# A change to a kernel

A Trainium2 kernel in raw Bass. Each change is traced through the code before it is run; then its result is given, and at the end why.

## The inputs

From the reference program:

~~~python
D_MODEL = 1024
BATCH = 1
SEQ = 256
DEPTH = 2
DEC_BATCH = 8
DEC_SEQ = 8
PAST_LEN = 2048
PAGE_SIZE = 128
D_MIX = D_MODEL
D_A = D_MIX // 2
N_A = 64
H_A = D_A // N_A
D_B = D_MIX - D_A
H_B = 4
DK_B = D_B // H_B
R_W = 64
R_A = 64
R_G = 128
RWKV_COLS = 3 * D_A + R_W + R_A + R_G
MLSTM_COLS = 4 * D_B + 2 * H_B
IN_COLS = RWKV_COLS + MLSTM_COLS
RWKV_SPLITS = [D_A, 2 * D_A, 3 * D_A, 3 * D_A + R_W, 3 * D_A + R_W + R_A]
MLSTM_SPLITS = [2 * D_B, 3 * D_B, 4 * D_B, 4 * D_B + H_B]
CONV_W = 4
CHUNK = 64
D_FF = 2816
ALPHA = (2.0 * DEPTH) ** 0.25
BETA = (8.0 * DEPTH) ** -0.25
LN_EPS = 1e-5
GN_EPS = 64e-5
MH_EPS = 1e-6
kernel_name = 'hymba_rwkv7_mlstm_macaron_deepnorm_step'
~~~

The reference program's inputs, by name, type and shape:

~~~text
x_prompt: float32 [1, 256, 1024]
x_sample: float32 [8, 8, 1024]
state_shift: float32 [2, 8, 1792]
state_wkv: float32 [2, 8, 8, 64, 64]
state_conv: float32 [2, 8, 3, 1024]
state_C: float32 [2, 8, 4, 128, 128]
state_n: float32 [2, 8, 4, 128]
state_m: float32 [2, 8, 4]
ffn1_wg: float32 [2, 1024, 2816]
ffn1_wu: float32 [2, 1024, 2816]
ffn1_wd: float32 [2, 2816, 1024]
ln1_g: float32 [2, 1024]
ln1_b: float32 [2, 1024]
w_in: float32 [2, 1024, 3848]
mu_shift: float32 [2, 1792]
w0: float32 [2, 512]
w2: float32 [2, 64, 512]
a0: float32 [2, 512]
a2: float32 [2, 64, 512]
g2: float32 [2, 128, 512]
k_k: float32 [2, 512]
k_a: float32 [2, 512]
r_k: float32 [2, 8, 64]
gn_g: float32 [2, 512]
gn_b: float32 [2, 512]
conv_w: float32 [2, 4, 1024]
conv_b: float32 [2, 1024]
i_bias: float32 [2, 4]
f_bias: float32 [2, 4]
mh_g: float32 [2, 512]
w_out: float32 [2, 1024, 1024]
ln2_g: float32 [2, 1024]
ln2_b: float32 [2, 1024]
ffn2_wg: float32 [2, 1024, 2816]
ffn2_wu: float32 [2, 1024, 2816]
ffn2_wd: float32 [2, 2816, 1024]
ln3_g: float32 [2, 1024]
ln3_b: float32 [2, 1024]
~~~

## The kernel

This version passes the check below. Parts that the changes do not touch are left out, as marked.

~~~python
import math
from contextlib import ExitStack
import concourse.bass as bass
from concourse import mybir
ALU = mybir.AluOpType
ACT = mybir.ActivationFunctionType
F32 = mybir.dt.float32
F32R = mybir.dt.float32r
AX_X = mybir.AxisListType.X
P = 128
NEG = -1e30
E_HALF = math.exp(-0.5)
class Signal:
    def __init__(self, sem, n, head=0):
        self.sem, self.n, self.head = sem, n, head
    def by(self, L, k):
        return L * self.n + (self.head + k)
def hymba_kernel(nc, I, O):
    DEPTH, DM, FF = I["ffn1_wg"].shape
    TP = I["x_prompt"].shape[1]
    SB, ST, _ = I["x_sample"].shape
    TS = SB * ST
    T = TP + TS
    HA, NA = I["state_wkv"].shape[2:4]
# ... lines 25 to 28 left out
    ALPHA = (2.0 * DEPTH) ** 0.25
# ... lines 30 to 32 left out
    KT = DM // P
    NFF = FF // P
    CH = 64
    NPC = TP // CH
    NCH = NPC + 1
    NJ = DA // P
    NRW = 3 * NJ + 2
    NQK = 2 * DB // P
    NIN = NQK + 2 * HB + NRW
    RCOLS = I["mu_shift"].shape[1]
    GCOL = RCOLS + 4 * DB
    LEAD = CW - 1
    SEG = LEAD + ST
    S0C = LEAD + TP
    W = S0C + SB * SEG
# ... lines 48 to 50 left out
    RS = 4
# ... lines 52 to 54 left out
    WI = U1 + FFN
    WO = WI + NIN
    U2 = WO + KT
    NPOS = U2 + FFN
    LOOK = 3
# ... lines 60 to 66 left out
    with ExitStack() as ctx:
# ... lines 68 to 80 left out
        spare = sb("spare", [P, 2 * KT * T])
        z = sb("z", [P, KT, T])
        ident = sb("ident", [P, P])
# ... lines 84 to 89 left out
        bmask = sb("bmask", [P, SB])
# ... lines 91 to 112 left out
        def area(at, *dims, rows=P, of=scratch):
            n = math.prod(dims)
            assert at + n <= of.shape[1], (at, dims)
            v = of[0:rows, at:at + n]
            if len(dims) == 1:
                return v
            names = " ".join(f"d{i}" for i in range(len(dims)))
            return v.rearrange(f"p ({names}) -> p {names}", **{f"d{i}": d for i, d in enumerate(dims)})
# ... lines 121 to 130 left out
        zflat = z[:, :, :].rearrange("p a b -> p (a b)")
# ... lines 132 to 149 left out
        ar = area(5384, NJ, NCH, 2, CH)
        bk = area(7944, NJ, NCH, 2, CH)
# ... lines 152 to 157 left out
        e2 = area(4 * T, NJ, T, of=zflat)
        pq_wide = area(16584, NQK - 1, W)
        pq_last = area(0, 1, W, of=zflat)
        pq = [pq_wide[:, n, :] for n in range(NQK - 1)] + [pq_last[:, 0, :]]
        NCQ = 3
        cq = [area((1 + i) * W, W, of=zflat) for i in range(NCQ)]
        scores = area(21064, NCH, NJ, 2, 2, CH)
        uv = area(16584, NCH, NJ, 2, CH)
        bkh = area(0, NJ, NCH, 2, CH, of=spare)
# ... lines 167 to 173 stand in the diff
        state = area(9224, 2, NJ, NA)
        sdec = area(9736, NJ, NA)
        rsb = area(9992, NJ, NA)
        ysq = area(10248, NJ, NA)
        rsb_s = area(20168, NJ, NA)
        ctail = area(9224, 2 * DB, rows=LEAD * (SB + 1))
        kt = area(0, NTT, HB, DK, of=ring)
        va = area(1536, NTT, HB, DK + 1, of=ring)
        rexp = area(3084, HB * P, of=ring)
        wexp = area(3596, HB, P, of=ring)
        num = area(4108, NTT, HB, DK + 1, of=ring)
        tail = area(6144, RCOLS, rows=SB + 1, of=ring)
        wkv_rows = area(6144, SB, NJ, NA, of=ring)
# ... lines 187 to 190 left out
        inter = area(27720, 36)
        hsq = area(0, 2 * HB * DK, of=spare)
        vmask = [area(1536, SB, DK, rows=TS, of=spare), area(15304, SB, DK, rows=TS)]
# ... lines 194 to 201 stand in the diff
        pwkv_out = area(7432, NJ, NA)
        ya = area(21064, NJ, T)
        PART = [slice(q * CH, (q + 1) * CH) for q in range(2)]
        bank = [ctx.enter_context(nc.psum_tensor(f"bank{i}", [P, 512], F32)) for i in range(8)]
        raw_in = [signal(f"raw_in{s}", 0) for s in range(RS)]
# ... lines 207 to 295 left out
        NLV = [6] * NPC + [3]
        NSTEP = sum(NLV)
        t1_mm = signal("t1_mm", NSTEP - NCH)
        t1_ready = signal("t1_ready", NSTEP)
        x_mm = signal("x_mm", NSTEP)
        x_copied = signal("x_copied", NSTEP)
# ... lines 302 to 313 left out
        y_ready = signal("y_ready", NPC)
        rs_ready = signal("rs_ready", 1)
        us_ready = signal("us_ready", 2)
        ys_ready = signal("ys_ready", 1)
        s_mm = signal("s_mm", NPC)
        s_ready = signal("s_ready", NPC)
        memory_terms = signal("memory_terms", NJ)
# ... lines 321 to 349 left out
        def bcast(ap, dim, n):
            sh = list(ap.shape)
            sh[dim] = n
            return ap.broadcast_to(sh)
# ... lines 354 to 361 left out
        def heads4(b, at=0):
# ... lines 363 to 510 left out
        def side(pe, L, k):
# ... lines 512 to 516 left out
            if k < VALUES:
                for i, n in enumerate(range(4 * k, min(4 * k + 4, NRW))):
                    last = pe.transpose(b[0:SB + 1, i * P:(i + 1) * P], tails[:, n, :], ident[:, :])
            elif k < KEYS:
                c = k - VALUES
                for j in range(NJ):
                    for q, part in enumerate(PART):
                        last = pe.matmul(b[PART[1 - q], j * CH:(j + 1) * CH],
                                         rm[part, 2 * NJ + j, c * CH:(c + 1) * CH], ident[part, part],
                                         start=True, stop=True)
            elif k < RVS:
# ... lines 528 to 530 left out
                for j in range(NJ):
                    for kind in range(2):
                        last = pe.matmul(b[PART[q ^ kind], j * NA:(j + 1) * NA], bkh[PART[q], j, c, kind, :],
                                         ident[PART[q], PART[q]], start=True, stop=True)
# ... lines 535 to 543 stand in the diff
                    last = pe.transpose(b[0:LEAD * (SB + 1), i * P:(i + 1) * P],
                                        ends[:, 4 * (k - ENDS) + i, :, :].rearrange("p s j -> p (s j)"), ident[:, :])
            else:
                if k == MEMS:
                    pe.wait_ge(wkv_in.sem, wkv_in.by(L, 16))
                for i in range(2):
                    for j in range(NJ):
                        for part in PART:
                            at = (i * NJ + j) * NA
                            last = pe.matmul(b[part, at:at + NA], wkv_rows[part, 2 * (k - MEMS) + i, j, :],
# ... lines 554 to 590 stand in the diff
                pe.wait_ge(ab_ready.sem, ab_ready.by(L, 1))
            if c < 2:
                pe.wait_ge(out_ready.sem, out_ready.by(L, NIN - NRW - 2 + 2 * c))
            else:
                pe.wait_ge(score_ready.sem, score_ready.by(L, 2 * c - 2))
            for j in range(NJ):
                for q, part in enumerate(PART):
                    for kind in range(2):
                        mm = pe.matmul(bank[score_bank(c) + q][PART[q ^ kind], j * P:(j + 1) * P],
                                       bk[part, j, c, kind, :], ar[part, j, c, :, :].rearrange("p s t -> p (s t)"),
# ... lines 601 to 605 left out
        def own_part_of_y(pe, out, c):
            for j in range(NJ):
                for q, part in enumerate(PART):
                    last = pe.matmul(out[part, j * NA:(j + 1) * NA], scores[:, c, j, q, 1, :], uv[:, c, j, q, :],
                                     start=(j == 0), stop=False, skip_group_check=True)
            return last
        def samples_memory_products(pe, L):
            pe.wait_ge(side_copied.sem, side_copied.by(L, NSIDE))
            sums = bank[3][:, :].rearrange("p (j s t) -> p j s t", j=NJ, s=2)
            for j in range(NJ):
                for b in range(SB):
                    for q, part in enumerate(PART):
                        last = pe.matmul(sums[part, j, :, b * ST:(b + 1) * ST], s0[part, b, j, :],
                                         ar[part, j, NPC, :, b * ST:(b + 1) * ST], start=True, stop=True)
            last.then_inc(samples_mm.sem, 1)
# ... lines 621 to 635 stand in the diff
            pe.wait_ge(us_ready.sem, us_ready.by(L, 2))
            own_part_of_y(pe, bank[3], NPC)
            for j in range(NJ):
                for part in PART:
                    last = pe.matmul(bank[3][part, j * NA:(j + 1) * NA], s0sum[part, j, 1, :], ident[part, part],
                                     start=False, stop=True, skip_group_check=True)
            last.then_inc(samples_mm.sem, 1)
        def samples_memory_after(pe, L, j):
            if j == 0:
                pe.wait_ge(left_done.sem, left_done.by(L, NLEFT))
            pe.wait_ge(memory_terms.sem, memory_terms.by(L, j + 1))
            for q, part in enumerate(PART):
                pe.matmul(bank[4 + j][part, :], uv[:, NPC, j, q, :], bktm[j][q], start=True, stop=False,
                          skip_group_check=True)
            for b in range(SB):
                for q, part in enumerate(PART):
                    last = pe.matmul(bank[4 + j][part, b * NA:(b + 1) * NA], s0[part, b, j, :],
                                     decay[part, b, j, :], start=False, stop=(b == SB - 1), skip_group_check=True)
            last.then_inc(ss_mm.sem, 1)
        def recurrence(pe, L):
            for c in range(NPC):
                if c == 0:
                    pe.wait_ge(x_copied.sem, x_copied.by(L, NSTEP))
                    pe.wait_ge(side_copied.sem, side_copied.by(L, ENDS))
                    rhs = yr[:, slot(0), :, :]
# ... lines 661 to 668 stand in the diff
                        samples_memory_products(pe, L)
                    if c == 2:
                        samples_u(pe, L)
                    if c == 3:
                        samples_memory_after(pe, L, 0)
# ... lines 674 to 681 stand in the diff
                    side(pe, L, NSIDE - 1)
                    left_over(pe, L, NLEFT - 2)
                if c == 1:
# ... lines 685 to 691 left out
                for j in range(NJ):
                    for q, part in enumerate(PART):
                        last = pe.matmul(bank[0][part, (NJ + j) * NA:(NJ + j + 1) * NA], bkt[c][:, j, q, :],
                                         uv[:, c, j, q, :], start=True, stop=True)
                last.then_inc(s_mm.sem, 1)
                if c:
                    pe.wait_ge(y_ready.sem, y_ready.by(L, c))
                last = own_part_of_y(pe, bank[2], c)
                if c:
                    for j in range(NJ):
                        for part in PART:
                            last = pe.matmul(bank[2][part, j * NA:(j + 1) * NA], ar[part, j, c, 1, :],
# ... lines 704 to 707 left out
            pe.wait_ge(y_ready.sem, y_ready.by(L, NPC))
            for half, chunks_ in enumerate(((NPC, 0, 1, 2), (3,))):
                pe.wait_ge(yn_ready.sem, yn_ready.by(L, half + 1))
# ... lines 711 to 722 left out
        def tensor_mixers(pe, L):
# ... lines 724 to 735 left out
            pe.wait_ge(score_ready.sem, score_ready.by(L, 2 * NCH))
# ... lines 737 to 823 left out
        def copy_gate_columns(act, L):
            act.wait_ge(cols_turned.sem, cols_turned.by(L, 1))
            act.activation(n0[:, :, :], bank[4][:, 64:64 + SB * HB].rearrange("p (b h) -> p b h", b=SB), ACT.Copy)
            for n in range(NTT):
                rows = TT[n][1]
                src = bank[4][0:rows, n * 3 * HB:(n + 1) * 3 * HB].rearrange("p (q h) -> p q h", q=3)
# ... lines 830 to 839 left out
        def copy_values(act, L, n):
            rows = TT[n][1]
            act.wait_ge(kv_turned.sem, kv_turned.by(L, NTT + n + 1))
            act.activation(va[0:rows, n, :, 0:DK], bank[(7, 4, 5)[n]][0:rows, :].rearrange("p (h d) -> p h d", h=HB),
                           ACT.Copy).then_inc(kv_ready.sem, 1)
# ... lines 845 to 857 left out
        def copy_nums(act, L, n):
# ... lines 859 to 862 left out
            act.activation(num[0:rows, n, 3, :], bank[5][0:rows, 0:DK + 1], ACT.Copy).then_inc(num_ready.sem, 1)
# ... lines 864 to 869 left out
        def copy_side(act, L, k):
            act.wait_ge(side_mm.sem, side_mm.by(L, k + 1))
            b = bank[7]
            if k < VALUES:
                n = min(512, RCOLS - k * 512)
                last = act.activation(tail[:, k * 512:k * 512 + n], b[0:SB + 1, 0:n], ACT.Copy)
            elif k < KEYS:
                for q in range(2):
                    rows = PART[1 - q]
                    last = act.activation(uv[rows, k - VALUES, :, q, :], heads4(b)[rows], ACT.Copy)
            elif k < RVS:
                c, q = (k - KEYS) // 2, (k - KEYS) % 2
                last = act.activation(bkt[c][:, :, q, :], heads4(b), ACT.Copy)
            elif k < ENDS:
                chunks_ = RV[k - RVS]
                last = act.activation(yr[:, slot(chunks_[0]):slot(chunks_[-1]) + 1, :, :].rearrange(
                    "p c j v -> p (c j v)"), b[:, 0:len(chunks_) * NJ * NA], ACT.Copy)
            elif k < MEMS:
                i = k - ENDS
                last = act.activation(ctail[:, i * 512:(i + 1) * 512], b[0:LEAD * (SB + 1), :], ACT.Copy)
            else:
                i = k - MEMS
                last = act.activation(s0[:, 2 * i:2 * i + 2, :, :].rearrange("p b j v -> p (b j v)"), b[:, :],
                                      ACT.Copy)
            last.then_inc(side_copied.sem, 1)
# ... lines 895 to 903 stand in the diff
                    act.wait_ge(samples_mm.sem, samples_mm.by(L, 1))
                    act.activation(s0sum[:, :, :, :].rearrange("p j s t -> p (j s t)"), bank[3][:, :],
                                   ACT.Copy).then_inc(s0sum_ready.sem, 1)
                act.wait_ge(u_mm.sem, u_mm.by(L, c + 1))
                act.activation(uv[PART[1], c, :, 1, :], heads4(bank[1])[PART[1]], ACT.Copy).then_inc(u_ready.sem, 1)
                if c == 0:
                    copy_side(act, L, NSIDE - 1)
                if c == 2:
                    act.wait_ge(samples_mm.sem, samples_mm.by(L, 3))
                    act.activation(uv[PART[1], NPC, :, 1, :], heads4(bank[3])[PART[1]],
                                   ACT.Copy).then_inc(us_ready.sem, 1)
                act.wait_ge(y_mm.sem, y_mm.by(L, c + 1))
                act.activation(yr[:, slot(c), :, :], heads4(bank[2]), ACT.Copy).then_inc(y_ready.sem, 1)
                if c == 2:
                    act.wait_ge(samples_mm.sem, samples_mm.by(L, 4))
                    act.activation(yr[:, slot(NPC), :, :], heads4(bank[3]), ACT.Copy).then_inc(ys_ready.sem, 1)
                    act.wait_ge(left_done.sem, left_done.by(L, NLEFT))
                    act.activation(xh[:, NJ:KT, :], og[:, :, :], ACT.Copy).then_inc(yb_hi.sem, 1)
                    for n in range(LOOK):
                        split_hi(WO + n)
            for part in range(2):
                cols_ = slice(0, NPC * NJ) if part == 0 else slice(NPC * NJ, NCH * NJ)
                act.wait_ge(gvar_ready.sem, gvar_ready.by(L, part + 1))
                act.activation(gnst[:, 1, cols_], gnst[:, 1, cols_], ACT.Sqrt).then_inc(gsd_ready.sem, 1)
            for j in range(NJ):
                act.wait_ge(ss_mm.sem, ss_mm.by(L, j + 1))
                act.activation(wkv_out[:, :, j, :], bank[4 + j][:, :].rearrange("p (b k) -> p b k", b=SB),
                               ACT.Copy).then_inc(sw_ready.sem, 1)
            act.wait_ge(ss_mm.sem, ss_mm.by(L, NJ + 1))
            act.activation(pwkv_out[:, :, :], heads4(bank[4]), ACT.Copy).then_inc(sw_ready.sem, 1)
            for j in range(NJ):
                act.wait_ge(ya_ready.sem, ya_ready.by(L, j + 1))
                act.activation(xh[:, j, :], ya[:, j, :], ACT.Copy).then_inc(ya_hi.sem, 1)
# ... lines 937 to 964 left out
        def level_mask(lv):
            return bcast(lvmask[:, lv, :].rearrange("p (o t) -> p o t", o=1), 1, NJ)
# ... lines 967 to 989 left out
        def gate_sums(dve, L):
            tt, stt, ts = dve.tensor_tensor, dve.scalar_tensor_tensor, dve.tensor_scalar
# ... lines 992 to 1083 left out
        def conv(dve, L, n):
# ... lines 1085 to 1088 left out
            for j in range(CW):
                w = vec[:, V_CW + j * NQK + n:V_CW + j * NQK + n + 1]
                src = pq[n][:, j:j + W - LEAD]
# ... lines 1092 to 1105 left out
        def own_queries(dve, L, h):
            if h >= 2:
                dve.wait_ge(qm_used.sem, qm_used.by(L, h - 1))
            own = qm[h % 2].rearrange("p (b s) -> p b s", b=SB)[:, :, 0:ST]
# ... lines 1110 to 1150 left out
        def head_means(dve, L, g):
            rows, tiles, n, stat, heads, wide = head_views(g)
            tt, stt, ts = dve.tensor_tensor, dve.scalar_tensor_tensor, dve.tensor_scalar
# ... lines 1154 to 1168 left out
        def head_spreads(dve, L, g):
            rows, tiles, n, stat, heads, wide = head_views(g)
            tt, stt = dve.tensor_tensor, dve.scalar_tensor_tensor
# ... lines 1172 to 1191 left out
        def left_over_done(dve, L, u):
# ... lines 1193 to 1195 left out
            if kind == "C":
                h, half = i // 2, i % 2
# ... lines 1198 to 1224 left out
        def head_spread(dve, i):
            y = yr[:, i, :, :]
            mu, var_ = (gnst[:, k, i * NJ:(i + 1) * NJ] for k in range(2))
            dve.tensor_reduce(mu, y, AX_X, ALU.add)
            dve.drain()
            dve.tensor_scalar(mu, mu, 1.0 / NA, None, ALU.mult)
            dve.drain()
            dve.tensor_tensor(y, y, bcast(mu.rearrange("p (n o) -> p n o", o=1), 2, NA), ALU.subtract)
            dve.drain()
            dve.tensor_tensor(ysq[:, :, :], y, y, ALU.mult)
            dve.drain()
            dve.tensor_reduce(var_, ysq[:, :, :], AX_X, ALU.add)
            dve.drain()
            return dve.tensor_scalar(var_, var_, 1.0 / NA, GN_EPS, ALU.mult, ALU.add)
        def vector_recurrence(dve, L, split_lo):
            tt, stt = dve.tensor_tensor, dve.scalar_tensor_tensor
            for c in range(NPC):
                if c:
                    dve.wait_ge(r_mm.sem, r_mm.by(L, c))
                    tt(rsb[:, :, :], heads4(bank[0]), yr[:, slot(c), :, :], ALU.add).then_inc(r_ready.sem, 1)
                dve.wait_ge(u_mm.sem, u_mm.by(L, c + 1))
                dve.tensor_copy(uv[PART[0], c, :, 0, :], heads4(bank[1])[PART[0]]).then_inc(u_ready.sem, 1)
# ... lines 1247 to 1252 stand in the diff
                    last = dve.tensor_copy(state[:, 1, :, :], heads4(bank[0], 1))
                else:
                    last = tt(state[:, (c + 1) % 2, :, :], sdec[:, :, :], heads4(bank[0], 1), ALU.add)
                last.then_inc(s_ready.sem, 1)
                if c + 1 < NPC:
                    dve.drain()
                    tt(sdec[:, :, :], state[:, (c + 1) % 2, :, :],
                       bcast(dlast[:, :, c + 1:c + 2], 2, NA), ALU.mult)
# ... lines 1261 to 1264 left out
                if c == 1:
                    left_over_done(dve, L, NLEFT - 1)
                    dve.wait_ge(y_ready.sem, y_ready.by(L, 1))
                    head_spread(dve, slot(0))
# ... lines 1269 to 1287 stand in the diff
                dve.reciprocal(sd, sd)
# ... lines 1289 to 1294 stand in the diff
            for j in range(NJ):
                dve.drain()
                stt(out=ya[:, j, :], in0=ya[:, j, :], scalar=col(V_GB, j), in1=gg[:, j, :], op0=ALU.add,
# ... lines 1298 to 1304 left out
        def vector_mixers(dve, L, split_lo):
            tt = dve.tensor_tensor
            for c in range(NCH + 1):
                if c < NCH:
                    tri = scmask[:, 0 if c < NPC else 1, :, :].rearrange("p (o s) t -> p o (s t)", o=1)
                    for q in range(2):
                        dve.wait_ge(score_mm.sem, score_mm.by(L, 2 * c + q + 1))
                        tt(scores[:, c, :, q, :, :].rearrange("p j s t -> p j (s t)"),
                           bank[score_bank(c) + q][:, :].rearrange("p (j s) -> p j s", j=NJ), bcast(tri, 1, NJ),
                           ALU.mult).then_inc(score_ready.sem, 1)
                if c == 0:
                    dve.memset(va[:, :, :, DK:DK + 1], 1.0)
# ... lines 1317 to 1323 stand in the diff
                    tile_logs(dve, L, LOGS_AT.index(n))
                dve.wait_ge(t1_mm.sem, t1_mm.by(L, n - NCH + 1))
                tt(t1[:, c, :, :], heads4(bank[n % 2]), level_mask(lv), ALU.mult).then_inc(t1_ready.sem, 1)
                if n in PRODUCTS_AT:
                    tile_products(dve, L, PRODUCTS_AT.index(n))
                if n in ADDED_AT:
                    memory_added(dve, L, ADDED_AT.index(n))
                if n in QUERIES_AT:
                    own_queries(dve, L, 2 + QUERIES_AT.index(n))
                if n == INTER_AT:
                    inter_sums(dve, L)
                if n in MEANS_AT:
                    head_means(dve, L, MEANS_AT.index(n))
                if n in SPREADS_AT:
                    head_spreads(dve, L, SPREADS_AT.index(n))
# ... lines 1339 to 1343 left out
            vector_recurrence(dve, L, split_lo)
# ... lines 1345 to 1432 left out
        def start_layer(pool, L):
            at = 0
            lay = lambda w: w[bass.ds(L, 1)]
            for name, n in (("mu_shift", NRW), ("w0", NJ), ("a0", NJ), ("k_k", NJ), ("k_a", NJ), ("r_k", NJ),
                            ("gn_g", NJ), ("gn_b", NJ), ("mh_g", NJ), ("conv_b", NQK), ("conv_w", CW * NQK)):
                w = lay(I[name])
                if name == "r_k":
                    src = w.rearrange("l (j h) n -> (l j) (h n)", h=2)
                elif name == "conv_w":
                    src = w.rearrange("l c (n p) -> (l c n) p", p=P)
                else:
                    src = w.rearrange("l (n p) -> (l n) p", p=P)
                pool.dma_start(vrow1[at:at + n, :], src).then_inc(vrows_in.sem, 16)
                at += n
            assert at == NV1
            for i, name in enumerate(("ln1_g", "ln1_b", "ln2_g", "ln2_b", "ln3_g", "ln3_b")):
# ... lines 1449 to 1454 left out
        def load_small_weights(pool, L):
# ... lines 1456 to 1459 left out
            for q, at in enumerate((0, 32)):
                src = lay(I["w_in"])[:, :, GCOL + q * HB:GCOL + (q + 1) * HB].rearrange(
                    "l (k p) n -> p (l k) n", p=P)
                dma(gatew[:, :, at:at + HB], src).then_inc(gatew_in.sem, 16)
            for q, name in enumerate(("i_bias", "f_bias")):
# ... lines 1465 to 1468 left out
        def masked_values(pool, L, h):
            values = va[0:TS, 2, h, 0:DK].rearrange("t (o e) -> t o e", o=1)
            own = bmask[0:TS, :].rearrange("t (b o) -> t b o", o=1)
# ... lines 1472 to 1484 stand in the diff
            dma = pool.dma_start
            carry(pool)
            dma(lim[:, 8:8 + SB], lay(I["state_m"]).rearrange("l b h -> h (l b)"),
                allow_slow_non_contiguous=True).then_inc(m_in.sem, 16)
# ... lines 1489 to 1495 left out
            for c in range(NCH):
                pool.wait_ge(score_ready.sem, score_ready.by(L, 2 * c + 2))
                for q, part in enumerate(PART):
                    one = bcast(id64[part, :].rearrange("p (o t) -> p o t", o=1), 1, NJ)
                    last = pool.tensor_tensor(ati[part, c, :, :], scores[part, c, :, q, 0, :], one, ALU.add)
# ... lines 1501 to 1504 left out
            pool.tensor_tensor(two(bkh[:, :, 0:NPC, :, :]), two(bk[:, :, 0:NPC, :, :]),
                               bcast(dlast[:, :, 0:NPC].rearrange("p j (c o) -> p j c o", o=1), 3, 2 * CH), ALU.mult)
            for s in range(2):
                last = pool.tensor_tensor(
                    seqs(bkh[:, :, NPC, s, :]), seqs(bk[:, :, NPC, s, :]),
                    bcast(dlast[:, :, NPC:NPC + SB].rearrange("p j (c o) -> p j c o", o=1), 3, ST), ALU.mult)
# ... lines 1511 to 1537 left out
            pool.wait_ge(x_copied.sem, x_copied.by(L, NSTEP))
# ... lines 1539 to 1569 left out
        WO_BANKS = (5, 6, 7, 4)
        GROUP = (4, KT - 1, 4)
        @block.sync
        def _(sp):
# ... lines 1574 to 1577 left out
            for L in range(DEPTH):
                def load(p, i, src):
                    slot = slot_of(L, p)
# ... lines 1581 to 1583 left out
                    sp.dma_start(dst, src).then_inc(raw_in[slot].sem, 16)
                def columns(w, col, n=P):
                    return w[bass.ds(L, 1), :, bass.ds(col, n)].rearrange("l (k p) n -> p (l k) n", p=P)
                def ffn(base, wg, wu, wd):
                    def up(p, i):
                        d = p - base
                        src = columns(wg if d % 2 == 0 else wu, (i * (RS // 2) + d // 2) * P)
# ... lines 1591 to 1594 left out
                    for half in range(2):
                        first = base + NUP + half * NDN
                        def down(p, i):
                            src = wd[bass.ds(L, 1), bass.ds((i * RS + (p - first)) * 2 * P, 2 * P),
# ... lines 1599 to 1605 left out
                sp.wait_ge(lo_ready.sem, lo_ready.by(L, WO))
# ... lines 1607 to 1618 left out
                for h in range(HB):
                    sp.wait_ge(left_done.sem, left_done.by(L, LEFT.index(("C", 2 * h + 1)) + 1))
# ... lines 1621 to 1637 left out
        def _(pe):
# ... lines 1639 to 1646 left out
            for L in range(DEPTH):
# ... lines 1648 to 1659 left out
                def first_chunks(base, which, outs):
# ... lines 1661 to 1663 left out
                    for k in range(KT + 1):
                        if k < KT:
                            pe.wait_ge(xh_ready.sem, xh_ready.by(L, before + k + 1))
                            for n in range(LOOK):
                                slot = slot_of(L, base + n)
# ... lines 1669 to 1678 left out
                def first_mixes():
# ... lines 1680 to 1682 left out
                    for n in range(LOOK):
                        pe.wait_ge(lo_ready.sem, lo_ready.by(L, WO + n + 1))
# ... lines 1685 to 1704 left out
                def ffn(base, f, which):
# ... lines 1706 to 1719 left out
                    if f == 0:
                        pe.wait_ge(vrows_in.sem, vrows_in.by(L, 16 * 17))
                        pe.transpose(bank[7][:, 0:NV1], vrow1[0:NV1, :], ident[0:NV1, 0:NV1])
                        pe.transpose(bank[7][:, NV1:NV1 + NV2], vrow2[0:NV2, :],
                                     ident[0:NV2, 0:NV2]).then_inc(vec_turned.sem, 1)
# ... lines 1725 to 1766 left out
                first_chunks(WI, 1, [bank[n][:, 0:T] for n in range(LOOK)])
                for t in range(LOOK, NIN):
# ... lines 1769 to 1774 left out
                    if t == 9:
                        gate_product(pe, L)
                    if t == 12:
# ... lines 1778 to 1784 stand in the diff
                first_mixes()
                for p in range(WO + LOOK, WO + KT):
                    if p == WO + 3:
                        pe.wait_ge(sw_ready.sem, sw_ready.by(L, NJ + 1))
                    if p - WO >= 4:
                        pe.wait_ge(z_ready.sem, z_ready.by(L, KT + p - WO - 3))
                    chunk_of_columns(p, 0, bank[WO_BANKS[(p - WO) % 4]][:, 0:T])
# ... lines 1792 to 1795 left out
            for n, (at, rows) in enumerate(TT):
                for half in range(2):
                    for k in range(4):
                        last = pe.transpose(bank[2 * n + half][0:rows, k * P:(k + 1) * P],
                                            x[:, 4 * half + k, at:at + rows], ident[:, :])
                    last.then_inc(end_turned.sem, 1)
        @block.scalar
        def _(act):
            act.wait_ge(ident_ready.sem, 1)
            act.activation(early, ident[0:1, 0:1], ACT.Copy)
            for L in range(DEPTH):
                def split_hi(p, i=0):
                    slot = slot_of(L, p)
                    act.wait_ge(raw_in[slot].sem, 16 * (i + (L * NPOS + p) // RS + 1))
                    if L or p >= RS:
                        act.wait_ge(used.sem, used.by(L, RS * i + p - RS + 1))
                    act.activation(whi[:, slot, :], raw[:, slot, :], ACT.Copy).then_inc(hi_ready.sem, 1)
                def squares(first, last, which):
                    for o in range(first, last):
                        act.wait_ge(z_ready.sem, z_ready.by(L, which * KT + o + 1))
                        act.activation(sq[:, o, :], z[:, o, :], ACT.Square).then_inc(sq_ready.sem, 1)
# ... lines 1817 to 1834 left out
                def ffn(base, f, which, follow):
# ... lines 1836 to 1847 left out
                    if f == 0:
                        act.wait_ge(vec_turned.sem, vec_turned.by(L, 1))
                        act.activation(vec[:, :], bank[7][:, 0:NV1 + NV2], ACT.Copy).then_inc(vec_ready.sem, 1)
# ... lines 1851 to 1857 left out
                if L == 0:
                    for k in range(KT):
                        act.wait_ge(x0_ready.sem, k + 1)
                        act.activation(xh[:, k, :], x[:, k, :], ACT.Copy).then_inc(x0_hi.sem, 1)
# ... lines 1862 to 1865 left out
                for t in range(NIN):
# ... lines 1867 to 1889 left out
                    if t == 10:
                        first_exponents(act, L)
                    if t == 14:
# ... lines 1893 to 1904 stand in the diff
                act.wait_ge(end_turned.sem, 2 * n + 2)
                act.activation(xrows[0:rows, n, 4 * P:8 * P], bank[2 * n + 1][0:rows, :], ACT.Copy).then_inc(
                    end_high.sem, 1)
        @block.vector
        def _(dve):
# ... lines 1910 to 1914 left out
            for L in range(DEPTH):
                def split_lo(p, i=0):
                    slot = slot_of(L, p)
                    dve.wait_ge(hi_ready.sem, hi_ready.by(L, RS * i + p + 1))
                    dve.tensor_tensor(wlo[:, slot, :], raw[:, slot, :], whi[:, slot, :].bitcast(F32),
                                      ALU.subtract).then_inc(lo_ready.sem, 1)
                def residual(first, last, which, c, b0, done):
                    dve.wait_ge(xf_ready.sem, xf_ready.by(L, which * KT))
                    for o in range(first, last):
                        dve.wait_ge(used.sem, used.by(L, done(o)))
                        dve.scalar_tensor_tensor(out=z[:, o, :], in0=bank[b0 + (o - first) % 4][:, 0:T], scalar=c,
                                                 in1=x[:, o, :], op0=ALU.mult, op1=ALU.add).then_inc(
                            z_ready.sem, 1)
# ... lines 1928 to 1996 left out
                for t in range(NIN):
# ... lines 1998 to 2026 left out
                    if t == 20:
                        bonus_terms(dve, L)
# ... lines 2029 to 2037 stand in the diff
                dve.wait_ge(end_turned.sem, 2 * n + 1)
                dve.tensor_copy(xrows[0:rows, n, 0:4 * P], bank[2 * n][0:rows, :]).then_inc(end_low.sem, 1)
        @block.gpsimd
        def _(pool):
# ... lines 2042 to 2046 left out
            for L in range(DEPTH):
# ... lines 2048 to 2058 left out
                def group_sums(which):
                    for o in range(1, GROUP[which]):
                        for done, out, src in ((z_ready, zsum, z), (sq_ready, sqsum, sq)):
# ... lines 2062 to 2102 left out
~~~

## The check

Each version is built for the chip and then run in the instruction-level simulator with its race detector on. The run must end, and the outputs must be finite and agree with the reference within bounds. A version can fail by a data race, a semaphore race, a deadlock, NaN or inf, wrong values, a read of memory that it has not written, or a refusal by the build. The simulator fills memory that was never written with NaN and refuses most reads of bytes that still belong to an earlier tile.

## Change 1, to the kernel above

~~~diff
--- before.py
+++ after.py
@@ -167,7 +167,10 @@
         ati = area(2560, NCH, NJ, CH, of=spare)
         t1 = area(2560 + NCH * NJ * CH, NCH, NJ, CH, of=spare)
         xx = zflat.rearrange("p (c x j n) -> p c x j n", c=NCH, x=2, j=NJ)
-        xi, xti = xx[:, :, 0, :, :], xx[:, :, 1, :, :]
+        def xi(q, c, j):
+            return xx[PART[q], c, q, j, :]
+        def xti(q, c, j):
+            return xx[PART[1 - q], c, q, j, :]
         bkt = [area(at, NJ, 2, NA) for at in (26184, 26696, 19144, 19656, 27208)]
         yr = area(7944, NCH, NJ, NA)
         slot = lambda c: (c + 1) % NCH
@@ -194,8 +197,7 @@
         s0 = area(12744, SB, NJ, NA)
         s0sum = area(14792, NJ, 2, TS)
         decay = area(10504, SB, NJ, NA)
-        gaps = zflat.rearrange("p (c x r) -> p c x r", c=NCH, x=2)[:, 0:SB // 2, 0, :]
-        bktm_out = [area(2560, SB, P, of=spare), gaps.rearrange("p c (b n) -> p c b n", b=2),
+        bktm_out = [area(2560, SB, P, of=spare), area(2560 + NCH * NJ * CH, SB, P, of=spare),
                     area(0, SB, P, of=spare), area(15304, SB, P)]
         bktm = [[t[..., q * NA:(q + 1) * NA] for q in range(2)] for t in bktm_out]
         wkv_out = area(5384, SB, NJ, NA)
@@ -535,9 +537,9 @@
             elif k < ENDS:
                 for n, c in enumerate(RV[k - RVS]):
                     for j in range(NJ):
-                        for q, part in enumerate(PART):
+                        for q in range(2):
                             at = (n * NJ + j) * NA
-                            last = pe.matmul(b[part, at:at + NA], scores[PART[1 - q], c, j, q, 0, :],
+                            last = pe.matmul(b[PART[1 - q], at:at + NA], scores[PART[1 - q], c, j, q, 0, :],
                                              uv[PART[1 - q], c, j, q, :], start=True, stop=True)
             elif k < MEMS:
                 for i in range(4):
@@ -554,37 +556,42 @@
                                              ident[part, part], start=True, stop=True)
             last.then_inc(side_mm.sem, 1)
         LEVELS = [(lv, c) for lv in range(6) for c in range(NCH) if lv < NLV[c]]
+        def half_of(n, j):
+            at = (n % 2) * NJ * CH + j * CH
+            return slice(at, at + CH)
         def first_growth(pe, L, c):
             pe.wait_ge(t1_ready.sem, t1_ready.by(L, c + 1))
             if c >= 2:
                 pe.wait_ge(x_copied.sem, x_copied.by(L, c - 1))
             for j in range(NJ):
-                for part in PART:
-                    last = pe.matmul(bank[2 + c % 2][part, j * CH:(j + 1) * CH], xti[part, c, j, :],
-                                     ident[part, part], start=True, stop=True)
+                for q, part in enumerate(PART):
+                    pe.matmul(bank[2 + q][part, half_of(c, j)], t1[part, c, j, :], ident[part, part],
+                              start=True, stop=True)
+                for q, part in enumerate(PART):
+                    last = pe.matmul(bank[2 + q][PART[1 - q], half_of(c, j)], ident[part, part], t1[part, c, j, :],
+                                     start=True, stop=True)
             last.then_inc(x_mm.sem, 1)
         def product(pe, L, n):
             lv, c = LEVELS[n]
             pe.wait_ge(x_copied.sem, x_copied.by(L, LEVELS.index((lv - 1, c)) + 1))
             pe.wait_ge(t1_ready.sem, t1_ready.by(L, n - 1))
             for j in range(NJ):
-                for part in PART:
-                    last = pe.matmul(bank[n % 2][part, j * CH:(j + 1) * CH], ati[part, c, j, :], xi[part, c, j, :],
+                for q, part in enumerate(PART):
+                    last = pe.matmul(bank[n % 2][PART[1 - q], j * CH:(j + 1) * CH], ati[part, c, j, :], xi(q, c, j),
                                      start=True, stop=True)
             last.then_inc(t1_mm.sem, 1)
         def grow(pe, L, n):
             lv, c = LEVELS[n]
             pe.wait_ge(t1_ready.sem, t1_ready.by(L, n + 1))
             pe.wait_ge(x_copied.sem, x_copied.by(L, n - 1))
-            if lv < NLV[c] - 1:
-                for j in range(NJ):
-                    for part in PART:
-                        pe.matmul(bank[2 + n % 2][part, j * CH:(j + 1) * CH], xti[part, c, j, :], t1[part, c, j, :],
+            for j in range(NJ):
+                if lv < NLV[c] - 1:
+                    for q in range(2):
+                        pe.matmul(bank[2 + q][PART[q], half_of(n, j)], xti(q, c, j), t1[PART[1 - q], c, j, :],
                                   start=True, stop=True)
-            for j in range(NJ):
-                for part in PART:
-                    last = pe.matmul(bank[2 + n % 2][part, (NJ + j) * CH:(NJ + j + 1) * CH], t1[part, c, j, :],
-                                     xti[part, c, j, :], start=True, stop=True)
+                for q in range(2):
+                    last = pe.matmul(bank[2 + q][PART[1 - q], half_of(n, j)], t1[PART[1 - q], c, j, :], xti(q, c, j),
+                                     start=True, stop=True)
             last.then_inc(x_mm.sem, 1)
         def scores_of_chunk(pe, L, c):
             if c == 0:
@@ -621,15 +628,15 @@
         def samples_r(pe, L):
             pe.wait_ge(s0sum_ready.sem, s0sum_ready.by(L, 1))
             for j in range(NJ):
-                for part in PART:
-                    last = pe.matmul(bank[3][part, j * NA:(j + 1) * NA], s0sum[part, j, 0, :], ident[part, part],
-                                     start=True, stop=True)
+                for q, part in enumerate(PART):
+                    last = pe.matmul(bank[3][PART[1 - q], j * NA:(j + 1) * NA], s0sum[part, j, 0, :],
+                                     ident[part, part], start=True, stop=True)
             last.then_inc(samples_mm.sem, 1)
         def samples_u(pe, L):
             pe.wait_ge(rs_ready.sem, rs_ready.by(L, 1))
             for j in range(NJ):
-                for part in PART:
-                    last = pe.matmul(bank[3][part, j * NA:(j + 1) * NA], xti[part, NPC, j, :], rsb_s[part, j, :],
+                for q, part in enumerate(PART):
+                    last = pe.matmul(bank[3][part, j * NA:(j + 1) * NA], xti(q, NPC, j), rsb_s[PART[1 - q], j, :],
                                      start=True, stop=True)
             last.then_inc(samples_mm.sem, 1)
         def samples_y(pe, L):
@@ -661,8 +668,8 @@
                 else:
                     pe.wait_ge(s_ready.sem, s_ready.by(L, c))
                     for j in range(NJ):
-                        for part in PART:
-                            last = pe.matmul(bank[0][part, j * NA:(j + 1) * NA], ar[part, j, c, 0, :],
+                        for q, part in enumerate(PART):
+                            last = pe.matmul(bank[0][PART[1 - q], j * NA:(j + 1) * NA], ar[part, j, c, 0, :],
                                              state[part, c % 2, j, :], start=True, stop=True)
                     last.then_inc(r_mm.sem, 1)
                     if c == 1:
@@ -674,8 +681,8 @@
                     pe.wait_ge(r_ready.sem, r_ready.by(L, c))
                     rhs = rsb[:, :, :]
                 for j in range(NJ):
-                    for part in PART:
-                        last = pe.matmul(bank[1][part, j * NA:(j + 1) * NA], xti[part, c, j, :], rhs[part, j, :],
+                    for q, part in enumerate(PART):
+                        last = pe.matmul(bank[1][part, j * NA:(j + 1) * NA], xti(q, c, j), rhs[PART[1 - q], j, :],
                                          start=True, stop=True)
                 last.then_inc(u_mm.sem, 1)
                 if c == 0:
@@ -895,9 +902,12 @@
         def copy_growth(act, L, n):
             lv, c = LEVELS[n]
             act.wait_ge(x_mm.sem, x_mm.by(L, n + 1))
-            lo, hi = int(lv == NLV[c] - 1), 1 + int(lv > 0)
-            act.activation(xx[:, c, lo:hi, :, :].rearrange("p x j s -> p (x j s)"),
-                           bank[2 + n % 2][:, lo * NJ * CH:hi * NJ * CH], ACT.Copy).then_inc(x_copied.sem, 1)
+            half = slice((n % 2) * NJ * CH, (n % 2 + 1) * NJ * CH)
+            for q in range(2):
+                rows = slice(0, P) if lv < NLV[c] - 1 else PART[1 - q]
+                last = act.activation(xx[rows, c, q, :, :].rearrange("p j s -> p (j s)"), bank[2 + q][rows, half],
+                                      ACT.Copy)
+            last.then_inc(x_copied.sem, 1)
         def scalar_recurrence(act, L, split_hi):
             for c in range(NPC):
                 if c == 1:
@@ -1247,6 +1257,11 @@
                 if c == 2:
                     dve.wait_ge(samples_mm.sem, samples_mm.by(L, 3))
                     dve.tensor_copy(uv[PART[0], NPC, :, 0, :], heads4(bank[3])[PART[0]]).then_inc(us_ready.sem, 1)
+                    dve.wait_ge(y_ready.sem, y_ready.by(L, 2))
+                    head_spread(dve, slot(1))
+                if c == 3:
+                    dve.wait_ge(ys_ready.sem, ys_ready.by(L, 1))
+                    head_spread(dve, slot(NPC))
                 dve.wait_ge(s_mm.sem, s_mm.by(L, c + 1))
                 if c == 0:
                     dve.wait_ge(ends_left.sem, ends_left.by(L, 32))
@@ -1269,19 +1284,13 @@
                     dve.wait_ge(samples_mm.sem, samples_mm.by(L, 2))
                     tt(rsb_s[:, :, :], heads4(bank[3]), yr[:, slot(NPC), :, :], ALU.add).then_inc(rs_ready.sem, 1)
                 if c == 2:
-                    dve.wait_ge(y_ready.sem, y_ready.by(L, 2))
-                    head_spread(dve, slot(1))
                     dve.wait_ge(yb_hi.sem, yb_hi.by(L, 1))
                     tt(xl[:, NJ:KT, :], og[:, :, :], xh[:, NJ:KT, :].bitcast(F32), ALU.subtract).then_inc(
                         yb_split.sem, 1)
-            dve.wait_ge(ys_ready.sem, ys_ready.by(L, 1))
-            head_spread(dve, slot(NPC))
             dve.wait_ge(y_ready.sem, y_ready.by(L, 3))
             head_spread(dve, slot(2)).then_inc(gvar_ready.sem, 1)
             dve.wait_ge(y_ready.sem, y_ready.by(L, NPC))
             head_spread(dve, slot(3)).then_inc(gvar_ready.sem, 1)
-            for n in range(LOOK):
-                split_lo(WO + n)
             for part, (first, n) in enumerate(((0, NPC), (NPC, 1))):
                 dve.wait_ge(gsd_ready.sem, gsd_ready.by(L, part + 1))
                 sd = gnst[:, 1, first * NJ:(first + n) * NJ]
@@ -1289,6 +1298,8 @@
                 dve.drain()
                 ys = yr[:, first:first + n, :, :].rearrange("p c j v -> p (c j) v")
                 tt(ys, ys, bcast(sd.rearrange("p (n o) -> p n o", o=1), 2, NA), ALU.mult).then_inc(yn_ready.sem, 1)
+            for n in range(LOOK):
+                split_lo(WO + n)
             dve.wait_ge(y_back.sem, y_back.by(L, 1))
             stt(out=ya[:, 0, :], in0=bank[0][:, 0:T], scalar=col(V_GG, 0), in1=bonus[:, 0, :], op0=ALU.mult,
                 op1=ALU.add)
@@ -1317,7 +1328,7 @@
                     dve.wait_ge(qk_ready.sem, qk_ready.by(L, NQK))
                 if c:
                     dve.wait_ge(ati_ready.sem, ati_ready.by(L, c))
-                    tt(xti[:, c - 1, :, :], ati[:, c - 1, :, :], level_mask(0), ALU.mult).then_inc(t1_ready.sem, 1)
+                    tt(t1[:, c - 1, :, :], ati[:, c - 1, :, :], level_mask(0), ALU.mult).then_inc(t1_ready.sem, 1)
             for n in range(NCH, NSTEP):
                 lv, c = LEVELS[n]
                 if n in LOGS_AT:
@@ -1472,13 +1483,8 @@
             pool.tensor_tensor(vmask[h % 2], bcast(values, 1, SB), bcast(own, 2, DK),
                                ALU.mult).then_inc(vmask_ready.sem, 1)
         def memory_term(pool, L, j):
-            if j == 1:
-                own = bcast(bmask[:, 0:SB].rearrange("p (c b o) -> p c b o", b=2, o=1), 3, P)
-                src = bkt[NPC][:, j, :, :].rearrange("p (o u q) n -> p o u (q n)", o=1, u=1)
-                src = bcast(bcast(src, 1, SB // 2), 2, 2)
-            else:
-                own = bcast(bmask[:, :].rearrange("p (b o) -> p b o", o=1), 2, P)
-                src = bcast(bkt[NPC][:, j, :, :].rearrange("p (o q) n -> p o (q n)", o=1), 1, SB)
+            own = bcast(bmask[:, :].rearrange("p (b o) -> p b o", o=1), 2, P)
+            src = bcast(bkt[NPC][:, j, :, :].rearrange("p (o q) n -> p o (q n)", o=1), 1, SB)
             pool.tensor_tensor(bktm_out[j], src, own, ALU.mult).then_inc(memory_terms.sem, 1)
         def pool_mixers(pool, L):
             lay = lambda w: w[bass.ds(L, 1)]
@@ -1778,7 +1784,7 @@
                         key_norms(pe, L)
                     if t == 15:
                         bonus_sums(pe, L)
-                    if t == 22:
+                    if t == 24:
                         gate_columns(pe, L)
                     in_tile(t)
                 tensor_mixers(pe, L)
@@ -1893,12 +1899,16 @@
                         logarithms(act, L)
                     if t == 17:
                         second_exponents(act, L)
-                    if t == 22:
+                    if t == 24:
                         copy_gate_columns(act, L)
                 scalar_mixers(act, L, split_hi)
-                for p in range(WO, WO + KT):
-                    split_hi(p + LOOK)
-                    squares(p - WO, p - WO + 1, 1)
+                split_hi(WO + LOOK)
+                split_hi(WO + LOOK + 1)
+                squares(0, LOOK, 1)
+                split_hi(WO + LOOK + 2)
+                for p in range(LOOK, KT):
+                    split_hi(WO + p + LOOK)
+                    squares(p, p + 1, 1)
                 layer_norm(1)
                 ffn(U2, 1, 2, range(NPOS, NPOS + LOOK) if L + 1 < DEPTH else [])
             for n, (_, rows) in enumerate(TT):
@@ -2029,9 +2039,16 @@
                     if 20 <= t < 20 + NQK:
                         conv(dve, L, t - 20)
                 vector_mixers(dve, L, split_lo)
-                for p in range(WO, WO + KT):
-                    split_lo(p + LOOK)
-                    residual(p - WO, p - WO + 1, 1, 1.0 / ALPHA, WO_BANKS[(p - WO) % 4], lambda o: WO + o + 1)
+                def mixed(p):
+                    residual(p, p + 1, 1, 1.0 / ALPHA, WO_BANKS[p % 4], lambda o: WO + o + 1)
+                split_lo(WO + LOOK)
+                for p in range(LOOK):
+                    mixed(p)
+                split_lo(WO + LOOK + 1)
+                split_lo(WO + LOOK + 2)
+                for p in range(LOOK, KT):
+                    mixed(p)
+                    split_lo(WO + p + LOOK)
                 layer_norm(1)
                 ffn(U2, 1, 2, range(NPOS, NPOS + LOOK) if L + 1 < DEPTH else [])
             for n, (_, rows) in enumerate(TT):
~~~

### Trace

1. Hunks in diff order.
   - `xi`/`xti` become functions over `xx` (zflat): `xi` on `PART[q]`, `xti` on `PART[1-q]`, both in plane x=q.
   - `bktm_out[1]` moves to `spare` at 2560+NCH·NJ·CH.
   - The RV product in `side` writes `b[PART[1-q]]`.
   - `first_growth`, `product` and `grow` use banks 2 and 3 by q, with the column half chosen by n%2.
   - `samples_r`, `samples_u`, the r product and the u product swap halves (banks 3, 0, 1).
   - `copy_growth` makes two copies and one increment of `x_copied`.
   - DVE `head_spread(slot(1))` and `head_spread(slot(NPC))` move earlier, and three `split_lo` calls move later.
   - Level 0 goes into `t1` instead of `xti`.
   - `memory_term` drops its j==1 form.
   - `gate_columns` and its copy move from t 22 to 24.
   - The WO loops on ACT and DVE are reordered.

2. Layout. At level 0, `t1[part]` holds M for head q on its own rows. The first matmul, lhsT `t1[part]` with `ident[part, part]`, gives Mᵀ at `bank[2+q][PART[q]]`. The second, lhsT identity with rhs `t1[part]`, gives M at `PART[1-q]`. `copy_growth` puts plane q into `xx[:, c, q]`, so `xi(q)` is Mᵀ and `xti(q)` is M, as before. Operand rows agree within each matmul.

3. Later levels. `product` uses `ati[part]` and `xi(q)` on the same rows and writes `PART[1-q]`, so `t1` from level 1 holds head q on `PART[1-q]`. `grow` pairs `xti(q, c, j)` with `t1[PART[1-q]]`: same rows. Outputs go to `PART[q]` for xi and `PART[1-q]` for xti. At the last level only `PART[1-q]` is written, and the copy takes `rows = PART[1-q]`, so nothing unwritten is read. Values close.

4. Recurrence. RV, r and `samples_r` all land swapped, so `yr`, `rsb` and `rsb_s` hold head q on `PART[1-q]`. The u products read `xti(q, c, j)` with `rhs[PART[1-q]]` and write `part`, which is where the `uv` copies read. RV reads `uv[PART[1-q], c, j, q]`, the rows that `copy_side` wrote. Values close here too.

5. Banks in growth. The old code wrote `bank[2 + n % 2]`, so consecutive n used different banks. The new code writes banks 2 and 3 for every n and alternates only the column half (NJ·CH=256 fp32 columns, one half of a 512-column bank). Does something keep ACT's copy of n−1 apart from PE's write of n?
   - c=0: PE waits `t1_ready` 1, writes banks 2 and 3 columns 0:256, then `x_mm`=1. ACT starts `bank[2][:, 0:256]`, then `bank[3][:, 0:256]`.
   - c=1: PE waits `t1_ready` 2 only, since `if c >= 2` skips `x_copied`. It writes banks 2 and 3 columns 256:512 on both partition halves.
   - c=2: it waits `x_copied` 1, which says copy 0 is over, but copy 1 may still be reading.

6. The same question in `grow`. With NCH=5 and NSTEP=27, n=10 waits `x_copied` n−1=9, so copies 0 to 8 are done. Copy 9 reads half 1 of banks 2 and 3 while PE writes half 0. n=26 waits for 25, leaving copy 25 open. `t1_ready` n+1 comes from DVE reading bank n%2, not from ACT. `product` of n waits for the copy of `(lv-1, c)`, several steps older, so even a product issued between two grows does not demand copy n−1. The order of calls in `tensor_mixers` is left out, but the waits it could add in the printed helpers concern older copies.

7. Does a disjoint half save it? The Trainium skill's PSUM page says the collision is per bank and 32-partition quadrant, not per address: a TensorE write against a ScalarE access to disjoint columns of the bank raises the error too. The new accesses share quadrants of banks 2 and 3. The remaining printed code keeps this rule: `product` alternates whole banks, the split `uv` copies read opposite partition halves, and u waits `r_ready` before `s_mm` touches bank 0 again. So this is an unordered access to a shared bank, from c=1 on.

8. Row tiles. Each of banks 2 and 3 takes one row tile per quadrant at levels above 0 (rows `PART[1-q]`) and at level 0 (rows `PART[q]`). The swapped r and u products write different quadrants from different row tiles. No conflict there.

9. `spare`. T=320, so `spare` has 5120 columns. `bktm_out[1]` takes 3840 to 4864, inside `t1` (3840 to 5120). Pool's terms stand after `x_copied` NSTEP, and the last copy follows the last `grow`, so `t1` is dead. Level 1 overwrites `t1[c]` after `t1_mm`, whose product waited for the level-0 copy, so that closes.

10. DVE moves. At c=2, `y_ready` 2 is ACT's copy of chunk 1, already independent of DVE's chunk 2. At c=3, `ys_ready` needs `samples_mm` 4, which needs `us_ready` 2, given at c=2; ACT itself awaits it before copying u of chunk 3, so PE issues it before `s_mm` of chunk 3. No cycle shows. `gvar_ready` still follows all the spreads of its part.

11. WO tail. ACT splits WO+3 and WO+4 (`used` WO+1), then squares 0 to 2, then WO+5. DVE does `split_lo(WO+3)`, `mixed` 0 to 2, then lo of WO+4 and WO+5. PE at WO+3 needs only lo of WO+3; at WO+4 it needs z 0. The last trip p=7 splits WO+10 on both, the same set as before. The moved `split_lo(WO+n)` precede `first_mixes`' need and wait for hi given at c=2. The move to t=24 is even on PE and ACT; DVE's consumers of those columns are left out.

12. Forecast: the data flow holds and no cycle is found. The fault met first is in `first_growth`: PE may write banks 2 and 3 for c=1 while ACT still copies c=0 out of those banks, repeated through `grow`. The bytes differ and the bank does not, so the expected failure is an unordered bank conflict.

Verdict before the run: it fails with a data race (chance of passing: 27 in 100).

### Result

The version failed with a data race.

~~~text
PsumBankConflict: PSUM bank conflict (core 0): Activation READ(bank2) and the earlier PE WRITE(bank2) both use PSUM bank 2, partitions 0-31, and nothing orders them: the earlier instruction is PE instruction #2537 and engine Activation is only synchronized with PE instructions through #2528.
Prior Instruction I-2987 :  PE Matmult out=[dt.float32@bank2_set+320:[[512, 64], [1, 64]]] in=[dt.float32@ident_set:[[128, 64], [1, 64]], dt.float32@spare_set+4160:[[5120, 64], [1, 64]]] start_tensor_calc=True stop_tensor_calc=True tile_size=(64, 64) tile_position=(0, 0) 
Current Instruction I-10360 : ACT Activation wait:S[x_mm]>=1 out=[dt.float32@z_set:[[2560, 128], [1, 256]]] in=[dt.float32@bank2_set:[[512, 128], [1, 256]], 0, 1, 0] func=ActivationFunctionType.Copy 
~~~

## Trying a fix

Steps 5 to 7 found it: ACT's `bank[2]` copy for c=0 meets PE's c=1 write at bank2+320. The waits must count copy n−1 in `first_growth` and `grow`; that also orders the row-tile switch at n=5, which step 8 missed. Separate banks per q must stay.

~~~diff
--- before.py
+++ after.py
@@ -562,6 +562,6 @@
         def first_growth(pe, L, c):
             pe.wait_ge(t1_ready.sem, t1_ready.by(L, c + 1))
-            if c >= 2:
-                pe.wait_ge(x_copied.sem, x_copied.by(L, c - 1))
+            if c:
+                pe.wait_ge(x_copied.sem, x_copied.by(L, c))
             for j in range(NJ):
                 for q, part in enumerate(PART):
@@ -584,5 +584,5 @@
             lv, c = LEVELS[n]
             pe.wait_ge(t1_ready.sem, t1_ready.by(L, n + 1))
-            pe.wait_ge(x_copied.sem, x_copied.by(L, n - 1))
+            pe.wait_ge(x_copied.sem, x_copied.by(L, n))
             for j in range(NJ):
                 if lv < NLV[c] - 1:
~~~

With x_copied at n, both reads of step n−1 are over before PE writes banks 2 and 3 again. The copy of n−1 needs only x_mm n, already given by PE, so the printed helpers form no cycle. The left-out call order in `tensor_mixers` and its ACT counterpart could still deadlock under the tighter wait, and left-out users of `spare` or the gate columns could hide a second fault. Passing is somewhat likelier than not. Chance of passing: 66 in 100.

The patched version failed with a data race.

~~~text
RaceCondition: Single-core race (core 0)
WRITE(xl) without proper synchronization with prior op WRITE(spare) which is Pool instruction #195, but this WRITE is only synchronized with Pool instructions through #193.
Prior Instruction I-14409 :  PL TensorTensor out=[dt.float32@spare_set+3840:[[5120, 128], [1, 1024]]] in=[dt.float32@scratch_set+27336:[[27840, 128], [0, 8], [1, 128]], dt.float32@bmask_set:[[8, 128], [1, 8], [0, 128]]] op=AluOpType.mult  update:S[memory_terms]++1
Current Instruction I-12580 : DVE TensorTensor wait:S[yb_hi]>=1 out=[dt.float32r@xl_set+1280:[[2560, 128], [1, 1280]]] in=[dt.float32@scratch_set:[[27840, 128], [1, 1280]], dt.float32@xh_set+1280:[[2560, 128], [1, 1280]]] op=AluOpType.subtract  update:S[yb_split]++1
~~~

### A second try, on top of the first

The first fault is gone: both waits held and the run reached the recurrence at c=2. A second fault, hidden until now, shows. Pool writes `bktm_out[1]` at spare+3840, 1024 columns. DVE's early write of `xl[:, NJ:KT]`, 1280 columns at xl+1280, overlaps it; xl likely starts at spare 2560. DVE is synchronized with Pool only through #193, not #195. Step 9 checked `t1` alone. The change's move out of `gaps` set this off. A DVE wait on `memory_terms` would still let xl overwrite the term before `samples_memory_after` reads it. The term needs other bytes. After growth each plane of `xx` holds only one live half. Copying the last level of both heads into plane 0, whose `xi` rows are dead by then, frees plane 1 for it.

~~~diff
--- before.py
+++ after.py
@@ -172,4 +172,6 @@
         def xti(q, c, j):
             return xx[PART[1 - q], c, q, j, :]
+        def inverse(q, c, j):
+            return xx[PART[1 - q], c, 0, j, :]
         bkt = [area(at, NJ, 2, NA) for at in (26184, 26696, 19144, 19656, 27208)]
         yr = area(7944, NCH, NJ, NA)
@@ -198,5 +200,6 @@
         s0sum = area(14792, NJ, 2, TS)
         decay = area(10504, SB, NJ, NA)
-        bktm_out = [area(2560, SB, P, of=spare), area(2560 + NCH * NJ * CH, SB, P, of=spare),
+        gaps = zflat.rearrange("p (c x r) -> p c x r", c=NCH, x=2)[:, 0:SB // 2, 1, :]
+        bktm_out = [area(2560, SB, P, of=spare), gaps.rearrange("p c (b n) -> p c b n", b=2),
                     area(0, SB, P, of=spare), area(15304, SB, P)]
         bktm = [[t[..., q * NA:(q + 1) * NA] for q in range(2)] for t in bktm_out]
@@ -637,5 +640,5 @@
             for j in range(NJ):
                 for q, part in enumerate(PART):
-                    last = pe.matmul(bank[3][part, j * NA:(j + 1) * NA], xti(q, NPC, j), rsb_s[PART[1 - q], j, :],
+                    last = pe.matmul(bank[3][part, j * NA:(j + 1) * NA], inverse(q, NPC, j), rsb_s[PART[1 - q], j, :],
                                      start=True, stop=True)
             last.then_inc(samples_mm.sem, 1)
@@ -683,5 +686,5 @@
                 for j in range(NJ):
                     for q, part in enumerate(PART):
-                        last = pe.matmul(bank[1][part, j * NA:(j + 1) * NA], xti(q, c, j), rhs[PART[1 - q], j, :],
+                        last = pe.matmul(bank[1][part, j * NA:(j + 1) * NA], inverse(q, c, j), rhs[PART[1 - q], j, :],
                                          start=True, stop=True)
                 last.then_inc(u_mm.sem, 1)
@@ -906,5 +909,6 @@
             for q in range(2):
                 rows = slice(0, P) if lv < NLV[c] - 1 else PART[1 - q]
-                last = act.activation(xx[rows, c, q, :, :].rearrange("p j s -> p (j s)"), bank[2 + q][rows, half],
+                plane = q if lv < NLV[c] - 1 else 0
+                last = act.activation(xx[rows, c, plane, :, :].rearrange("p j s -> p (j s)"), bank[2 + q][rows, half],
                                       ACT.Copy)
             last.then_inc(x_copied.sem, 1)
@@ -1484,6 +1488,11 @@
                                ALU.mult).then_inc(vmask_ready.sem, 1)
         def memory_term(pool, L, j):
-            own = bcast(bmask[:, :].rearrange("p (b o) -> p b o", o=1), 2, P)
-            src = bcast(bkt[NPC][:, j, :, :].rearrange("p (o q) n -> p o (q n)", o=1), 1, SB)
+            if j == 1:
+                own = bcast(bmask[:, 0:SB].rearrange("p (c b o) -> p c b o", b=2, o=1), 3, P)
+                src = bkt[NPC][:, j, :, :].rearrange("p (o u q) n -> p o u (q n)", o=1, u=1)
+                src = bcast(bcast(src, 1, SB // 2), 2, 2)
+            else:
+                own = bcast(bmask[:, :].rearrange("p (b o) -> p b o", o=1), 2, P)
+                src = bcast(bkt[NPC][:, j, :, :].rearrange("p (o q) n -> p o (q n)", o=1), 1, SB)
             pool.tensor_tensor(bktm_out[j], src, own, ALU.mult).then_inc(memory_terms.sem, 1)
         def pool_mixers(pool, L):
~~~

Plane 1 of chunks 0 to 3 offers 4 times 256 columns, exactly SB times P, and Pool writes it after `x_copied` NSTEP. `inverse` reads the bytes that the last copies wrote, with operand rows unchanged. The j==1 shapes are those of the passing kernel. The risks are a left-out order of Pool's term or of z's next writer, and a further race in the moved head spreads or the WO tail. Passing is likelier than not. Chance of passing: 72 in 100.

The patched version passed the check.

The pass confirms both parts together, in the simulator's order; the patched version was not run on a chip. The patch cures both faults. It gives up the overlap of ACT's copy with the next growth write, which leaves the column halves of `half_of` without purpose, and the change's move of `bktm_out[1]`. The first try's "which step 8 missed" is not shown either way. `grow` at n=5 already waits for `t1_ready` 6, so product 5 is over; that covers the level-0 writes of c=4 only if product 5 stands after them in PE's order, and that order, in `tensor_mixers`, is left out. The start of `xl` was guessed, and marked likely. The second try's claim that a DVE wait on `memory_terms` would still let `xl` overwrite the term before its read is not shown either: the call of `samples_memory_after` for j=1 is left out, and the message reports only the two writes.

## Why change 1 failed

The first rule is per bank and quadrant, even at disjoint columns; it comes from the Trainium skill's PSUM page. A TensorE write overlapping a ScalarE read there raises a hardware error and mostly gives wrong reads, so a chip is exposed too. Before the change, `bank[2 + n % 2]` let the same waits guard a whole bank last used two steps earlier.

The second rule is that a buffer's new place must be free from its first write to its last read, against every writer in between, not only against its former holder. `bktm_out[1]` is written after growth and read by `samples_memory_after`. DVE writes `xl[:, NJ:KT]` at c = 2 over the same bytes, and the message shows that nothing orders that write after Pool's. Its order against the read is not printed. Before the change `gaps` kept the term in z, away from `spare`.

The trace in hindsight. The forecast was right about the first failure, and steps 5 to 7 decided it.

Two statements are wrong, and neither bears on the verdict. Step 1 puts `product` on banks 2 and 3 by q with a column half: it writes `bank[n % 2]`, banks 0 and 1, as step 7 says. Step 11 says that PE at WO+3 needs only lo of WO+3: the printed code also waits there for `sw_ready`, a wait that the change leaves as it was.

Step 8 names a different row tile for level 0 than for the levels above it, but does not ask what orders the last write of the one before the first write of the other into the same bank and quadrant. The printed lines do not settle it for the change as made; the first try's wait does order it.

Step 9 fell short. That `t1` is dead does not make its bytes free, since `xl` shares them, and the second run failed there. The declaration of `xl` is left out, but DVE's c = 2 write is printed, so the lifetime of the moved term was a question to raise. The moved head spreads, the WO order and the shift to t=24 passed in the patched version, but no run tested them alone.

To carry over. When a double buffer of two PSUM banks becomes two column halves of the same banks, recheck each wait: one that admits an outstanding copy of the previous step no longer keeps TensorE and ScalarE out of one bank and quadrant. When a buffer moves, check its new bytes against each writer until its last read.
